# Vector-engine step bookkeeping after the x/conformer projection loop, and placement of the last conformer channel block's taps in the A-branch/SSD loop

A Trainium2 kernel in raw Bass, reviewed for correctness before it was run.

## The reference

~~~python
import math
import jax, jax.numpy as jnp
from jax import lax
import numpy as np
D_MODEL = 1024
BATCH = 1
SEQ = 1024
DEPTH = 1
CHUNK = 64
N_META = 16
SSD_PAD = (-N_META) % CHUNK
D_MIX = 2 * D_MODEL
D_A = D_MIX // 4
D_B = D_MIX // 2
D_C = D_MIX // 4
CONV_A_K = 3
SSM_HEAD_DIM = 64
SSM_HEADS = D_B // SSM_HEAD_DIM
SSM_GROUPS = 2
SSM_HPG = SSM_HEADS // SSM_GROUPS
SSM_STATE = 128
SSM_CONV_K = 4
CONF_K = 31
NORM_EPS = 1e-6
LN_EPS = 1e-5
IN_SIZES = [D_A, D_A, D_A, D_A,
            D_B, D_B, SSM_GROUPS * SSM_STATE, SSM_GROUPS * SSM_STATE, SSM_HEADS,
            D_C, D_C, D_C]
N_IN = int(sum(IN_SIZES))
IN_SPLITS = [int(v) for v in np.cumsum(IN_SIZES)[:-1]]
kernel_name = "hybrid_conv_ssd_conformer_trunk"
def rmsnorm(x, g):
    xf = x.astype(jnp.float32)
    y = xf * lax.rsqrt(jnp.mean(xf * xf, axis=-1, keepdims=True) + NORM_EPS)
    return (y * g.astype(jnp.float32)).astype(x.dtype)
def layernorm(x, g, b):
    xf = x.astype(jnp.float32)
    mu = jnp.mean(xf, axis=-1, keepdims=True)
    var = jnp.mean(jnp.square(xf - mu), axis=-1, keepdims=True)
    y = (xf - mu) * lax.rsqrt(var + LN_EPS)
    return (y * g.astype(jnp.float32) + b.astype(jnp.float32)).astype(x.dtype)
def causal_dwconv(x, w, b=None):
    k, c = w.shape
    out = lax.conv_general_dilated(
        x, w.astype(x.dtype).reshape(k, 1, c), window_strides=(1,), padding=[(k - 1, 0)],
        dimension_numbers=('NWC', 'WIO', 'NWC'), feature_group_count=c)
    if b is not None:
        out = out + b.astype(x.dtype)
    return out
def ssd_scan(x, b_mat, c_mat, dt_raw, dt_bias, a_log, d_skip):
    in_dtype = x.dtype
    f32 = jnp.float32
    bsz, l, _ = x.shape
    dt = jax.nn.softplus(dt_raw.astype(f32) + dt_bias.astype(f32))
    a = -jnp.exp(a_log.astype(f32))
    xg = x.astype(f32).reshape(bsz, l, SSM_GROUPS, SSM_HPG, SSM_HEAD_DIM)
    dtg = dt.reshape(bsz, l, SSM_GROUPS, SSM_HPG)
    xdt = xg * dtg[..., None]
    da = dtg * a.reshape(SSM_GROUPS, SSM_HPG)
    bm = b_mat.astype(f32).reshape(bsz, l, SSM_GROUPS, SSM_STATE)
    cm = c_mat.astype(f32).reshape(bsz, l, SSM_GROUPS, SSM_STATE)
    def front_pad(t):
        return jnp.pad(t, [(0, 0), (SSD_PAD, 0)] + [(0, 0)] * (t.ndim - 2))
    xdt, da, bm, cm = front_pad(xdt), front_pad(da), front_pad(bm), front_pad(cm)
    lp = l + SSD_PAD
    nc = lp // CHUNK
    xdt = xdt.reshape(bsz, nc, CHUNK, SSM_GROUPS, SSM_HPG, SSM_HEAD_DIM)
    bm = bm.reshape(bsz, nc, CHUNK, SSM_GROUPS, SSM_STATE)
    cm = cm.reshape(bsz, nc, CHUNK, SSM_GROUPS, SSM_STATE)
    da = da.reshape(bsz, nc, CHUNK, SSM_GROUPS, SSM_HPG).transpose(0, 3, 4, 1, 2)
    a_cum = jnp.cumsum(da, axis=-1)
    causal = jnp.tril(jnp.ones((CHUNK, CHUNK), dtype=bool))
    seg = a_cum[..., :, None] - a_cum[..., None, :]
    decay = jnp.exp(jnp.where(causal, seg, -jnp.inf))
    cb = jnp.einsum('bclgn,bcsgn->bcgls', cm, bm)
    y_diag = jnp.einsum('bcgls,bgecls,bcsgep->bclgep', cb, decay, xdt)
    decay_states = jnp.exp(a_cum[..., -1:] - a_cum)
    states = jnp.einsum('bclgn,bgecl,bclgep->bcgepn', bm, decay_states, xdt)
    chunk_decay = jnp.exp(a_cum[..., -1])
    def step(carry, inp):
        st, dec = inp
        new = carry * dec[..., None, None] + st
        return new, carry
    init = jnp.zeros((bsz, SSM_GROUPS, SSM_HPG, SSM_HEAD_DIM, SSM_STATE), f32)
    _, prev = lax.scan(step, init, (jnp.moveaxis(states, 1, 0), jnp.moveaxis(chunk_decay, 3, 0)))
    prev = jnp.moveaxis(prev, 0, 1)
    y_off = jnp.einsum('bclgn,bcgepn,bgecl->bclgep', cm, prev, jnp.exp(a_cum))
    y = (y_diag + y_off).reshape(bsz, lp, SSM_GROUPS, SSM_HPG, SSM_HEAD_DIM)[:, SSD_PAD:]
    y = y + xg * d_skip.astype(f32).reshape(SSM_GROUPS, SSM_HPG)[..., None]
    return y.reshape(bsz, l, D_B).astype(in_dtype)
def hybrid_mixer(h, w_in, w_out, conv_a_w, ssm_conv_w, ssm_conv_b, dt_bias, a_log, d_skip,
                 ssm_norm_g, conf_conv_w, conf_conv_b, conf_ln_g, conf_ln_b):
    proj = jnp.einsum('bld,dn->bln', h, w_in.astype(h.dtype))
    (a_b, a_c, a_x, a_z, b_z, b_x, b_bm, b_cm, b_dt, c_a, c_g, c_z) = jnp.split(proj, IN_SPLITS, axis=-1)
    y_a = a_b * causal_dwconv(a_c * a_x, conv_a_w) * jax.nn.silu(a_z)
    xbc = jax.nn.silu(causal_dwconv(jnp.concatenate([b_x, b_bm, b_cm], axis=-1), ssm_conv_w, ssm_conv_b))
    xs, bs, cs = jnp.split(xbc, [D_B, D_B + SSM_GROUPS * SSM_STATE], axis=-1)
    y_b = ssd_scan(xs, bs, cs, b_dt, dt_bias, a_log, d_skip)
    y_b = rmsnorm(y_b * jax.nn.silu(b_z), ssm_norm_g)
    u = c_a * jax.nn.sigmoid(c_g)
    u = causal_dwconv(u, conf_conv_w, conf_conv_b)
    u = layernorm(u, conf_ln_g, conf_ln_b)
    y_c = jax.nn.silu(u) * jax.nn.silu(c_z)
    y = jnp.concatenate([y_a, y_b, y_c], axis=-1)
    return jnp.einsum('blm,md->bld', y, w_out.astype(y.dtype))
def setup_inputs(seed: int = 0) -> dict:
    key = jax.random.key(seed)
    ks = jax.random.split(key, 20)
    f32 = jnp.float32
    x = jax.random.normal(ks[0], (BATCH, SEQ, D_MODEL), f32)
    meta = jax.random.normal(ks[1], (N_META, D_MODEL), f32)
    pre_g = 1.0 + 0.05 * jax.random.normal(ks[2], (DEPTH, D_MODEL), f32)
    post_g = 1.0 + 0.05 * jax.random.normal(ks[3], (DEPTH, D_MODEL), f32)
    w_in = jax.random.normal(ks[4], (DEPTH, D_MODEL, N_IN), f32) * D_MODEL ** -0.5
    w_out = jax.random.normal(ks[5], (DEPTH, D_MIX, D_MODEL), f32) * D_MIX ** -0.5
    conv_a_w = jax.random.normal(ks[6], (DEPTH, CONV_A_K, D_A), f32) * CONV_A_K ** -0.5
    n_xbc = D_B + 2 * SSM_GROUPS * SSM_STATE
    ssm_conv_w = jax.random.normal(ks[7], (DEPTH, SSM_CONV_K, n_xbc), f32) * SSM_CONV_K ** -0.5
    ssm_conv_b = 0.02 * jax.random.normal(ks[8], (DEPTH, n_xbc), f32)
    dt0 = jnp.exp(jax.random.uniform(ks[9], (DEPTH, SSM_HEADS), f32, math.log(1e-3), math.log(1e-1)))
    dt_bias = dt0 + jnp.log(-jnp.expm1(-dt0))
    a_log = jnp.log(jax.random.uniform(ks[10], (DEPTH, SSM_HEADS), f32, 1.0, 16.0))
    d_skip = 1.0 + 0.1 * jax.random.normal(ks[11], (DEPTH, SSM_HEADS), f32)
    ssm_norm_g = 1.0 + 0.05 * jax.random.normal(ks[12], (DEPTH, D_B), f32)
    conf_conv_w = jax.random.normal(ks[13], (DEPTH, CONF_K, D_C), f32) * CONF_K ** -0.5
    conf_conv_b = 0.02 * jax.random.normal(ks[14], (DEPTH, D_C), f32)
    conf_ln_g = 1.0 + 0.05 * jax.random.normal(ks[15], (DEPTH, D_C), f32)
    conf_ln_b = 0.02 * jax.random.normal(ks[16], (DEPTH, D_C), f32)
    return {"x": x, "meta": meta, "pre_g": pre_g, "post_g": post_g, "w_in": w_in, "w_out": w_out,
            "conv_a_w": conv_a_w, "ssm_conv_w": ssm_conv_w, "ssm_conv_b": ssm_conv_b,
            "dt_bias": dt_bias, "a_log": a_log, "d_skip": d_skip, "ssm_norm_g": ssm_norm_g,
            "conf_conv_w": conf_conv_w, "conf_conv_b": conf_conv_b,
            "conf_ln_g": conf_ln_g, "conf_ln_b": conf_ln_b}
def reference(x, meta, pre_g, post_g, w_in, w_out, conv_a_w, ssm_conv_w, ssm_conv_b,
              dt_bias, a_log, d_skip, ssm_norm_g, conf_conv_w, conf_conv_b, conf_ln_g, conf_ln_b):
    bsz = x.shape[0]
    meta_b = jnp.broadcast_to(meta.astype(x.dtype)[None], (bsz, N_META, D_MODEL))
    h = jnp.concatenate([meta_b, x], axis=1)
    for i in range(DEPTH):
        m = hybrid_mixer(rmsnorm(h, pre_g[i]), w_in[i], w_out[i], conv_a_w[i], ssm_conv_w[i],
                         ssm_conv_b[i], dt_bias[i], a_log[i], d_skip[i], ssm_norm_g[i],
                         conf_conv_w[i], conf_conv_b[i], conf_ln_g[i], conf_ln_b[i])
        h = h + rmsnorm(m, post_g[i])
    return h[:, N_META:]
_drawn_inputs = setup_inputs
def setup_inputs(seed=0):
    import zlib
    import numpy as np
    out = dict(_drawn_inputs(seed))
    spreads = {}
    factors = {'ssm_conv_b': 3.322,
     'conf_conv_b': 8.0,
     'conf_ln_g': 5.828,
     'conf_ln_b': 27.045,
     'ssm_norm_g': 3.367}
    for name, (base, spread) in spreads.items():
        noise = np.random.default_rng([zlib.crc32(name.encode()), seed]).standard_normal(out[name].shape)
        drawn = base * np.exp(spread * noise) if base else spread * noise
        out[name] = __import__('jax').numpy.asarray(drawn.astype(out[name].dtype))
    for name, factor in factors.items():
        out[name] = (out[name] * factor).astype(out[name].dtype)
    return out
~~~

## The kernel before

This version deadlocked:

~~~text
DeadlockException: Deadlock detected!
simulate(): machine quiescent with 17 timeline(s) still parked — deadlock:
  core 0 I-2034: parked on SemWait { wait: SyncWait { sync_type: semaphore, id: 117, ant_name: Some("wlo_done"), wait_mode: sem_ge_imm, wait_value: Some(21), wait_reg: None }, receive_overhead_ns: 12 }
  core 0 I-216: parked on SemWait { wait: SyncWait { sync_type: semaphore, id: 150, ant_name: Some("scan_done"), wait_mode: sem_ge_imm, wait_value: Some(1), wait_reg: None }, receive_overhead_ns: 0 }
  core 0 I-3965: parked on SemWait { wait: SyncWait { sync_type: semaphore, id: 120, ant_name: Some("dve_step"), wait_mode: sem_ge_imm, wait_value: Some(175), wait_reg: None }, receive_overhead_ns: 7 }
  core 0 I-3967: parked on DeviceAcquire { device: Engine { engine: DVE, component: WAIT_STAGE }, role: OTHER, parts: DeviceParts { mask: 65535, mode: 0 } }
  core 0 I-3969: parked on DeviceAcquire { device: Engine { engine: DVE, component: WAIT_STAGE }, role: OTHER, parts: DeviceParts { mask: 65535, mode: 0 } }
  core 0 I-3971: parked on DeviceAcquire { device: Engine { engine: DVE, component: WAIT_STAGE }, role: OTHER, parts: DeviceParts { mask: 65535, mode: 0 } }
  core 0 I-3973: parked on DeviceAcquire { device: Engine { engine: DVE, component: WAIT_STAGE }, role: OTHER, parts: DeviceParts { mask: 65535, mode: 0 } }
  core 0 I-3975: parked on DeviceAcquire { device: Engine { engine: DVE, component: WAIT_STAGE }, role: OTHER, parts: DeviceParts { mask: 65535, mode: 0 } }
[cut]
~~~

Parts that the change does not touch are left out, as marked.

~~~python
from contextlib import ExitStack
import concourse.bass as bass
from concourse import mybir
ALU = mybir.AluOpType
ACT = mybir.ActivationFunctionType
F32 = mybir.dt.float32
F32R = mybir.dt.float32r
P = 128
D = 1024
META = 16
SEQ = 1024
L = META + SEQ
KD = D // P
TOK = SEQ // P
D_A = D_C = 512
D_B = 1024
N_A, N_B, N_C = D_A // P, D_B // P, D_C // P
N_Y = N_A + N_B + N_C
HEADS, HD = 16, 64
GROUPS = 2
HPG = HEADS // GROUPS
GT = N_B // GROUPS
KA, KS, KC = 3, 4, 31
HALF = 512
NORM_EPS, LN_EPS = 1e-6, 1e-5
FULL = [(0, 348), (348, 346), (694, 346)]
REAL = [(META, HALF), (META + HALF, HALF)]
CREDIT = 1
# ... lines 29 to 45 left out
PH_FIRST = Phase(None, 1, [0, 1, 2], [FULL] * 3)
PH_XC = Phase(PH_FIRST, 3, [0, 1, 2, 0, 1], [FULL] * 5)
PH_X3 = Phase(PH_XC, 1, [0, 1, 2], [FULL] * 3)
PH_AS = Phase(PH_X3, 4, [0, 1, 0, 1], [FULL, FULL, REAL, REAL], [0, 1, 2, 0, 1, 2, 0, 1, 2, 3])
PH_Z0 = Phase(PH_AS, 1, [0, 1, 2], [REAL] * 3)
PH_Z = Phase(PH_Z0, 3, [0, 1, 2], [REAL] * 3)
PH_OUT = Phase(PH_Z, 2, [0, 1, 2, 0, 1, 0, 2, 1], [[]] * 8)
BY_TOKEN = (6, 7)
N_TILES = PH_OUT.tile(2, 0)
N_CHUNKS = PH_OUT.chunk0
OUT_K = [4, 5, 6, 7, 8, 9, 10, 11, 0, 1, 2, 3, 12, 13, 14, 15]
PRM = {}
# ... lines 58 to 61 left out
N_PRM = sum(n for _, n in PRM.values())
def hybrid_mixer_kernel(nc, xT, x, w_tiles, params, post_g, acum_dram, out):
    ctx = ExitStack()
    BASE = 288
# ... lines 66 to 71 left out
    PAD_C = KC - 1 - META
    U_STRIDE = (PAD_C + L + 7) // 8 * 8
    U_BEFORE = 3 * U_STRIDE - 3 * SEQ
    U = o
    YA = U + U_BEFORE
    XBC = U + 4 * U_STRIDE
    YC = XBC + 12 * L
    u4 = at("u4", U, [P, 4 * U_STRIDE])
    y_a = at("y_a", YA, [P, N_A, SEQ])
    xbc = at("xbc", XBC, [P, 12, L])
    y_c = at("y_c", YC, [P, N_C, SEQ])
    lo_a = at("lo_a", YA, [P, N_A, SEQ], F32R)
    lo_b = at("lo_b", XBC, [P, N_B, L], F32R)
    lo_c = at("lo_c", YC, [P, N_C, SEQ], F32R)
    z_c = at("z_c", XBC + N_B * L, [P, N_C, SEQ])
    part = at("part", XBC + N_B * L, [P, TOK, HALF])
    o = YC + N_C * SEQ
    w_raw = at("w_raw", o, [P, 3, 1024])
    w_lo = at("w_lo", o, [P, 3, 1024], F32R)
# ... lines 91 to 108 left out
    W = o
# ... lines 110 to 114 left out
    NDT = (TOK + 1) * HEADS
# ... lines 116 to 129 left out
    PAD_A = KA - 1
# ... lines 131 to 136 left out
    sqs = at("sqs", W + 3072, [P, SEQ])
    csq = at("csq", W + 4096, [P, N_C, SEQ])
    diag_c = at("diag_c", W + 8192, [P, TOK, P])
    ob = at("ob", W, [P, TOK, D])
# ... lines 141 to 144 left out
    ps = ctx.enter_context(nc.psum_tensor("ps", [P, 8, HALF], F32))
# ... lines 146 to 148 left out
    def sem(name):
        return ctx.enter_context(nc.semaphore(name))
# ... lines 151 to 162 left out
    meta_ready = sem("meta_ready")
    ssm_conv, ssm_silu, u_done, conf_done = map(sem, ("ssm_conv", "ssm_silu", "u_done", "conf_done"))
    e_in, ea_in = [sem("e_in0"), sem("e_in1")], sem("ea_in")
    staged, seg_done, exp_done, ea_exp = map(sem, ("staged", "seg_done", "exp_done", "ea_exp"))
# ... lines 167 to 196 left out
    def _(eng):
# ... lines 198 to 205 left out
        def next_w(ph, i, p):
            eng.wait_ge(in_done, ph.chunk(i, ph.first(p)))
            last = p + 1 == len(ph.slots)
            load_w(0 if last else ph.slots[p + 1], ph.tile(i, p + 1))
# ... lines 210 to 288 left out
    def _(eng):
# ... lines 290 to 378 left out
        with eng.Fori(0, PH_AS.rounds) as j:
# ... lines 380 to 425 left out
            for q in range(2):
                a, w = REAL[q]
                evac(ph, j, 8 + q, t1[:, a - META:a - META + w], ACT.Silu)
        for n in range(N_C):
            eng.wait_ge(cmid_done, n + 1)
            act(csq[:, n, :], y_c[:, n, :], ACT.Square).then_inc(csq_done, 1)
# ... lines 432 to 445 left out
        gate_z(PH_Z0, 0, 0, 2)
        for n in range(N_C):
            eng.wait_ge(cnorm_done, n + 1)
            act(y_c[:, n, :], y_c[:, n, :], ACT.Silu, scale=prm_col("ln_g", n), bias=prm_col("ln_b", n)).then_inc(csilu_done, 1)
# ... lines 450 to 505 left out
    def _(eng):
# ... lines 507 to 515 left out
        def chunk(ph, i, p, q, bank, a, w):
            if q == ph.first(p):
                eng.wait_ge(wlo_done, ph.tile(i, p) + 1)
# ... lines 519 to 593 left out
        with eng.Fori(0, PH_AS.rounds) as j:
# ... lines 595 to 628 left out
            tile(PH_AS, j, 3, [lambda: scan(m + 1, 0), lambda: scan(m + 1, 1)])
        eng.wait_ge(conf_done, 3 + PH_AS.rounds)
        eng.wait_ge(st_done, 2 * TOK + 1)
        eng.wait_ge(y_done, CREDIT + 2 * TOK)
        for h in range(2):
            for n in range(N_C):
                last = mm(ps[:, bX + h, :], ones_c[:], y_c[:, n, HALF * h:HALF * (h + 1)], start=(n == 0), stop=(n == N_C - 1))
        last.then_inc(cmean_done, 1)
        tile(PH_Z0, 0, 0)
        tile(PH_Z0, 0, 1)
        eng.wait_ge(csq_done, N_C)
        for t in range(TOK):
            for n in range(N_C):
                last = mm(ps[:, bX, t:t + 1], csq[:, n, P * t:P * (t + 1)], ones_c[:, 0:1], start=(n == 0), stop=(n == N_C - 1))
        last.then_inc(cvar_done, 1)
        tile(PH_Z0, 0, 2)
# ... lines 645 to 655 left out
        eng.wait_ge(in_evac, N_CHUNKS)
        eng.wait_ge(cnorm_done, N_C)
        with eng.Fori(0, 2) as h:
            def out_products(n, kk, t, opens=False, closes=False):
# ... lines 660 to 663 left out
                mm(ps[:, t, :], yh, lo, start=False, stop=False)
                return mm(ps[:, t, :], y_rest(k, P * t, P), hi, start=False, stop=closes)
            for n in range(BY_TOKEN[0]):
                eng.wait_ge(wlo_done, PH_OUT.tile(h, n) + 1)
                for kk in range(2):
                    opens, closes = (n, kk) in ((0, 0), (4, 0)), (n, kk) == (3, 1)
                    eng.wait_ge(ylo_done, 2 * n + kk + 1)
                    for t in range(TOK):
                        if opens:
                            if n == 0:
                                if t == bX:
                                    eng.wait_ge(bsd_done, 1)
                                eng.wait_ge(sum_done, CREDIT + h * (t + 1))
                            else:
                                eng.wait_ge(part_done, 8 * h + t + 1)
                        last = out_products(n, kk, t, opens, closes)
                        if closes:
                            last.then_inc(pass_done, 1)
                        elif kk == 1 and t == TOK - 1:
                            last.then_inc(out_done, 1)
            eng.wait_ge(wlo_done, PH_OUT.tile(h, BY_TOKEN[1]) + 1)
            eng.wait_ge(ylo_done, N_Y)
            for t in range(TOK):
                for n in BY_TOKEN:
                    for kk in range(2):
                        last = out_products(n, kk, t, closes=(n, kk) == (BY_TOKEN[1], 1))
                last.then_inc(pass_done, 1)
    @block.vector
    def _(eng):
        class Steps:
            def __init__(self):
                self.done, self.i, self.per, self.n = 0, None, 0, 0
            def enter(self, i, per):
                self.done, self.i, self.per, self.n = self.done + self.n, i, per, 0
            def leave(self, rounds):
                assert self.n == self.per, (self.n, self.per)
                self.done, self.i, self.n = self.done + rounds * self.per, None, 0
            def value(self, n=None):
                v = self.done + (self.n if n is None else n)
                return v if self.i is None else self.i * self.per + v
        steps = Steps()
        def step(ins):
            ins.then_inc(dve_step, 1)
            steps.n += 1
        def after(n=None):
            eng.wait_ge(dve_step, steps.value(n))
        def rest_w(slot, tile):
            eng.wait_ge(whi_done, tile + 1)
            eng.tensor_tensor(w_lo[:, slot, :], w_raw[:, slot, :], w_hi[:, slot, :].bitcast(F32), ALU.subtract).then_inc(wlo_done, 1)
        def rest_next(ph, i, p):
            rest_w(ph.slots[p + 1] if p + 1 < len(ph.slots) else 0, ph.tile(i, p + 1))
        for n, s in enumerate((y_done, xd_done, ssm_conv, ya_done, ab_done, zb_done, sum_done)):
            eng.memset(credits[:, n:n + 1], 0.0).then_inc(s, 1)
        def inverse(n):
            r = r_in[:, 3 * n:3 * n + 3]
            eng.wait_ge(sd_done, n + 1)
            step(eng.reciprocal(r, r))
            if n:
                eng.wait_ge(rbc_done, n)
            after()
            eng.tensor_tensor(diag_in[:], ident[:].unsqueeze(1).broadcast_to([P, 3, P]),
                              r.unsqueeze(2).broadcast_to([P, 3, P]), ALU.mult).then_inc(diag_done, 1)
        def normal(n):
            a, w = FULL[n]
            eng.wait_ge(rbc_done, n + 1)
            for k in range(KD):
                last = eng.scalar_tensor_tensor(x_in[:, k, a:a + w], x_in[:, k, a:a + w], prm_col("pre_g", k), ps[:, 4 + n, 0:w],
                                                ALU.mult, ALU.mult)
            last.then_inc(hn_done, 1)
        def rest_in(n):
            a, w = FULL[n]
            eng.wait_ge(hhi_done, n + 1)
            eng.tensor_tensor(h_lo[:, :, a:a + w], x_in[:, :, a:a + w], h_hi[:, :, a:a + w].bitcast(F32),
                              ALU.subtract).then_inc(h_ready, 1)
        eng.wait_ge(prm_in, 16)
        eng.wait_ge(consts, 10)
        rest_w(0, 0)
        inverse(0)
        normal(0)
        inverse(1)
        rest_in(0)
        normal(1)
        rest_w(1, 1)
        rest_w(2, 2)
        rest_in(1)
        inverse(2)
        normal(2)
        rest_in(2)
        for b in range(3):
            step(eng.memset(xr[b][:, 0:KS - 1], 0.0))
        for n in range(N_C):
            step(eng.memset(u4[:, U_STRIDE * n:U_STRIDE * n + PAD_C], 0.0))
        def gated(evacuated, n):
            eng.wait_ge(in_evac, evacuated)
            u = u4[:, bass.ds(n * U_STRIDE + PAD_C, L)]
            eng.tensor_tensor(u, u, sg[:], ALU.mult).then_inc(u_done, 1)
            eng.wait_ge(u_done, n + 1)
        rest_w(0, PH_XC.tile0)
        gated(PH_XC.chunk0, 0)
        eng.wait_ge(dtT_done, 1)
        eng.wait_ge(consts, 10)
        step(eng.tensor_copy(sp[0][0:META, 0:HEADS], ps[0:META, bO, 0:HEADS]))
        eng.tensor_copy(sp[0][:, HEADS:NDT], ps[:, bO, HEADS:NDT]).then_inc(dt_abs, 1)
        eng.wait_ge(dt_abs, 1)
        after()
        step(eng.tensor_scalar(sp[5][:], sp[0][:], 0.0, None, ALU.max))
        eng.wait_ge(dt_act, 1)
        step(eng.tensor_scalar(sp[1][:], sp[2][:], 2.0, None, ALU.add))
        after()
        step(eng.reciprocal(sp[1][:], sp[1][:]))
        after()
        step(eng.tensor_tensor(sp[1][:], sp[1][:], sp[2][:], ALU.mult))
        after()
        step(eng.tensor_tensor(sp[2][:], sp[1][:], sp[1][:], ALU.mult))
        after()
        step(eng.tensor_scalar(sp[3][:], sp[2][:], 1.0 / 15, None, ALU.mult))
        for c in (13, 11, 9, 7, 5, 3):
            after()
            step(eng.scalar_tensor_tensor(sp[3][:], sp[3][:], 1.0 / c, sp[2][:], ALU.add, ALU.mult))
        after()
        step(eng.scalar_tensor_tensor(sp[3][:], sp[3][:], 1.0, sp[1][:], ALU.add, ALU.mult))
        after()
        dt_all = dts[:, 0].rearrange("p c h -> p (c h)")
        step(eng.scalar_tensor_tensor(dt_all, sp[3][:], 2.0, sp[5][:], ALU.mult, ALU.add))
        after()
        eng.wait_ge(dt_act, 2)
        eng.scalar_tensor_tensor(sp[3][:].rearrange("p (c h) -> p c h", h=HEADS), dts[:, 0], -1.0,
                                 a_neg[:].unsqueeze(1).broadcast_to([P, TOK + 1, HEADS]), ALU.mult, ALU.mult).then_inc(dt_ready, 1)
        XC_TAPS = 28
        AS_TAPS = (KC - 3) // PH_AS.rounds
        conf_at = [0, 0, 0, 0]
        def conf_tap(i, k, conf_w):
            dst = odd[:] if k % 2 else y_c[:, bass.ds(i, 1), :].rearrange("p o l -> p (o l)")
            src = u4[:, bass.ds(i * U_STRIDE + k, SEQ)]
            after(conf_at[k % 2])
            if k == 0:
                step(eng.tensor_scalar(dst, src, conf_w[:, 0:1], conf_w[:, KC:KC + 1], ALU.mult, ALU.add))
            elif k == 1:
                step(eng.tensor_scalar(dst, src, conf_w[:, 1:2], None, ALU.mult))
            else:
                step(eng.scalar_tensor_tensor(dst, src, conf_w[:, k:k + 1], dst, ALU.mult, ALU.add))
            conf_at[k % 2] = steps.n
        def late_tap(r, k):
            w = prm_col("conf_w", r * (KC + 1), KC + 1)
            dst, src = y_c[:, r, :], u4[:, U_STRIDE * r + k:U_STRIDE * r + k + SEQ]
            after(conf_at[r])
            if k == 0:
                ins = eng.tensor_scalar(dst, src, w[:, 0:1], w[:, KC:KC + 1], ALU.mult, ALU.add)
            else:
                ins = eng.scalar_tensor_tensor(dst, src, w[:, k:k + 1], dst, ALU.mult, ALU.add)
            if k == KC - 1:
                ins.then_inc(conf_done, 1)
            else:
                step(ins)
                conf_at[r] = steps.n
        ssm_at = [0]
        def ssm_start(ph, i, r, n):
            eng.wait_ge(in_evac, ph.chunk(i, 3 * n + 3))
            eng.wait_ge(ssm_silu, CREDIT + 3 * r)
        def ssm_tap(n, k, ssm_w):
            dst, src, w = acc[n][:], xr[n][:, k:k + L], ssm_w[:, n * (KS + 1):(n + 1) * (KS + 1)]
            after(ssm_at[0])
            if k == 0:
                step(eng.tensor_scalar(dst, src, w[:, 0:1], w[:, KS:KS + 1], ALU.mult, ALU.add))
            elif k < KS - 1:
                step(eng.scalar_tensor_tensor(dst, src, w[:, k:k + 1], dst, ALU.mult, ALU.add))
            else:
                eng.scalar_tensor_tensor(dst, src, w[:, k:k + 1], dst, ALU.mult, ALU.add).then_inc(ssm_conv, 1)
            ssm_at[0] = steps.n
        XC_STEPS = 3 + XC_TAPS + 3 * (KS - 1)
        with eng.Fori(0, PH_XC.rounds) as i:
            steps.enter(i, XC_STEPS)
            ph = PH_XC
            step(eng.tensor_copy(cur_conf[:], prm[:, bass.ds(i * (KC + 1) + PRM["conf_w"][0], KC + 1)]))
            eng.wait_ge(ssm_conv, CREDIT + 3 * i)
            step(eng.tensor_copy(cur_ssm[:], prm[:, bass.ds(i * (3 * (KS + 1)) + PRM["ssm_w"][0], 3 * (KS + 1))]))
            conf_at[0:2] = [steps.n, steps.n]
            ssm_at[0] = steps.n
            for k in range(0, 3):
                conf_tap(i, k, cur_conf)
            rest_next(ph, i, 0)
            for k in range(3, 8):
                conf_tap(i, k, cur_conf)
            for n in range(3):
                ssm_start(ph, i, i, n)
                for k in range(KS):
                    ssm_tap(n, k, cur_ssm)
                    conf_tap(i, 8 + KS * n + k, cur_conf)
                    if k == 1:
                        rest_next(ph, i, n + 1)
            for k in range(20, 24):
                conf_tap(i, k, cur_conf)
            rest_next(ph, i, 4)
            for k in range(24, XC_TAPS):
                conf_tap(i, k, cur_conf)
            after()
            yc = y_c[:, bass.ds(i, 1), :].rearrange("p o l -> p (o l)")
            step(eng.tensor_tensor(yc, yc, odd[:], ALU.add))
            gated(ph.chunk(i, 15), i + 1)
        steps.leave(PH_XC.rounds)
        conf_at[:] = [steps.n] * N_C
        ssm_w = prm_col("ssm_w", 9 * (KS + 1), 3 * (KS + 1))
        ph = PH_X3
        for k in range(2):
            late_tap(3, k)
            late_tap(k, XC_TAPS)
        rest_next(ph, 0, 0)
        eng.wait_ge(cum_done, 1)
        flat = [dts[:, n].rearrange("p c h -> p (c h)") for n in range(4)]
        eng.tensor_copy(flat[1], ps[:, bX, 0:NDT]).then_inc(cum_copied, 1)
        step(eng.tensor_copy(flat[3], ps[:, bX, 256:256 + NDT]))
        eng.wait_ge(cum_copied, 1)
        after()
        eng.tensor_tensor(flat[2], flat[3], flat[1], ALU.subtract).then_inc(diff_done, 1)
        late_tap(3, 2)
        late_tap(2, XC_TAPS)
        eng.wait_ge(cumT_done, 1)
        eng.tensor_copy(acum_rows[:], ps[0:HEADS, bS:bS + 2, :].rearrange("p b c -> p (b c)")).then_inc(rows_ready, 1)
        eng.wait_ge(dec_done, 2)
        step(eng.tensor_tensor(dt_dec[0:META, :], dts[0:META, 0, 0, :], dts[0:META, 2, 0, :], ALU.mult))
        ssm_start(ph, 0, 3, 0)
        for k in range(KS):
            ssm_tap(0, k, ssm_w)
            if k < 3:
                late_tap(k, XC_TAPS + 1)
            if k == 1:
                rest_next(ph, 0, 1)
        ssm_start(ph, 0, 3, 1)
        for k in range(KS):
            ssm_tap(1, k, ssm_w)
            if k < 3:
                late_tap(k, XC_TAPS + 2)
        eng.wait_ge(turn_done, CREDIT)
        eng.tensor_copy(b_meta[:].rearrange("p g n -> p (g n)"), ps[0:META, bO, 0:2 * P]).then_inc(meta_ready, 1)
        for g in range(GROUPS):
            eng.tensor_tensor(xdt0[:, HPG * g:HPG * (g + 1), :], ps[0:META, bB + g, :].rearrange("p (h d) -> p h d", d=HD),
                              dt_dec[0:META, HPG * g:HPG * (g + 1)].unsqueeze(2).broadcast_to([META, HPG, HD]),
                              ALU.mult).then_inc(meta_ready, 1)
        rest_next(ph, 0, 2)
        ssm_start(ph, 0, 3, 2)
        for k in range(KS):
            ssm_tap(2, k, ssm_w)
        eng.wait_ge(scan_done, CREDIT)
        eng.tensor_copy(state[:].rearrange("p h d -> p (h d)"), banks(bS, 2)).then_inc(st_done, 1)
        AS_STEPS = 2 * (1 + GROUPS * (1 + 3)) + 1 + (KA - 1) + 1 + (AS_TAPS - 1)
        with eng.Fori(0, PH_AS.rounds) as j:
            steps.enter(j, AS_STEPS)
            ph = PH_AS
            m = j * 2
            def segs(m, g):
                eng.wait_ge(e_in[g], m * 16 + 16)
                for h in range(HPG):
                    ins = eng.tensor_scalar(e[g][:, h, :], e[g][:, h, :], cur_dt[:, 1, HPG * g + h:HPG * g + h + 1], 0.0,
                                            ALU.subtract, ALU.min)
                ins.then_inc(seg_done, 1)
            def prepare(m, g):
                if g == 0:
                    eng.wait_ge(turn_done, CREDIT + m * GROUPS + 1)
                    eng.tensor_tensor(b_cb[:], ps[:, bB, :].rearrange("p (a c) -> p a c", a=4), mask4[:], ALU.mult).then_inc(bcb_done, 1)
                eng.wait_ge(turn_done, CREDIT + m * GROUPS + g + 1)
                hs = slice(HPG * g, HPG * (g + 1))
                eng.tensor_tensor(xd[g][:], ps[:, bX, :].rearrange("p (h d) -> p h d", d=HD),
                                  cur_dt[:, 0, hs].unsqueeze(2).broadcast_to([P, HPG, HD]), ALU.mult).then_inc(xd_done, 1)
                eng.wait_ge(xd_done, CREDIT + m * GROUPS + g + 1)
                step(eng.tensor_tensor(xdd[g][:], xd[g][:], cur_dt[:, 2, hs].unsqueeze(2).broadcast_to([P, HPG, HD]), ALU.mult))
                eng.wait_ge(exp_done, m * GROUPS + g + 1)
                eng.wait_ge(bcb_done, m + 1)
                eng.tensor_tensor(e[g][:], e[g][:], b_cb[:, 2 + g, :].unsqueeze(1).broadcast_to([P, HPG, P]), ALU.mult).then_inc(m_done, 1)
            def current(m):
                eng.wait_ge(st_done, m * GROUPS + 1)
                step(eng.tensor_copy(cur_dt[:], dts[:, :, bass.ds(m + 1, 1), :].rearrange("p a o h -> p a (o h)")))
                after()
            def finish(m, g):
                eng.wait_ge(scan_done, CREDIT + m * GROUPS + g + 1)
                if g == 0:
                    eng.wait_ge(ea_exp, m + 1)
                step(eng.tensor_tensor(ytmp[:], ps[:, bO, :].rearrange("p (t l) -> p t l", t=GT), ea[:, GT * g:GT * (g + 1), :], ALU.mult))
                st = state[:, HPG * g:HPG * (g + 1), :]
                step(eng.tensor_tensor(st, st, cur_dt[:, 3, HPG * g:HPG * (g + 1)].unsqueeze(2).broadcast_to([P, HPG, HD]), ALU.mult))
                after()
                step(eng.tensor_tensor(ytmp[:], ytmp[:], ps[:, bY, :].rearrange("p (t l) -> p t l", t=GT), ALU.add))
                eng.tensor_tensor(st, st, ps[:, bS, :].rearrange("p (h d) -> p h d", d=HD), ALU.add).then_inc(st_done, 1)
                after()
                for t in range(GT):
                    dst = xbc[:, GT * g + t, bass.ds(m * P + META, P)]
                    ins = eng.scalar_tensor_tensor(dst, dst, prm_col("d_skip", GT * g + t), ytmp[:, t, :],
                                                   ALU.mult, ALU.add)
                ins.then_inc(y_done, 1)
            def last_conf(k0, k1):
                dst = y_c[:, 3, :]
                for k in range(k0, k1):
                    if k == 0:
                        step(eng.tensor_copy(cur_conf[:, 0:AS_TAPS], prm[:, bass.ds(j * AS_TAPS + (PRM["conf_w"][0] + 3 * (KC + 1) + 3), AS_TAPS)]))
                        eng.wait_ge(conf_done, j + 3)
                        conf_at[3] = steps.n
                    after(conf_at[3])
                    ins = eng.scalar_tensor_tensor(dst, u4[:, bass.ds(j * AS_TAPS + (3 * U_STRIDE + 3 + k), SEQ)],
                                                   cur_conf[:, k:k + 1], dst, ALU.mult, ALU.add)
                    if k == AS_TAPS - 1:
                        ins.then_inc(conf_done, 1)
                    else:
                        step(ins)
                        conf_at[3] = steps.n
            current(m)
            segs(m, 0)
            segs(m, 1)
            rest_next(ph, j, 0)
            prepare(m, 0)
            prepare(m, 1)
            last_conf(0, 2)
            rest_next(ph, j, 1)
            finish(m, 0)
            finish(m, 1)
            current(m + 1)
            segs(m + 1, 0)
            segs(m + 1, 1)
            rest_next(ph, j, 2)
            step(eng.tensor_copy(cur_a[:, 0:KA], prm[:, bass.ds(j * KA + PRM["conv_a"][0], KA)]))
            eng.wait_ge(in_evac, ph.chunk(j, 6))
            s = META - PAD_A
            eng.tensor_tensor(t1[:, 0:PAD_A + SEQ], t1[:, 0:PAD_A + SEQ], t2[:, s:L], ALU.mult).then_inc(au_done, 1)
            prepare(m + 1, 0)
            prepare(m + 1, 1)
            last_conf(2, 4)
            ya = y_a[:, bass.ds(j, 1), :].rearrange("p o l -> p (o l)")
            eng.wait_ge(au_done, j + 1)
            after()
            step(eng.tensor_scalar(ya, t1[:, 0:SEQ], cur_a[:, 0:1], None, ALU.mult))
            after()
            step(eng.scalar_tensor_tensor(ya, t1[:, 1:1 + SEQ], cur_a[:, 1:2], ya, ALU.mult, ALU.add))
            after()
            eng.scalar_tensor_tensor(ya, t1[:, 2:2 + SEQ], cur_a[:, 2:3], ya, ALU.mult, ALU.add).then_inc(aconv_done, 1)
            rest_next(ph, j, 3)
            eng.wait_ge(in_evac, ph.chunk(j, 8))
            eng.wait_ge(aconv_done, j + 1)
            eng.tensor_tensor(ya, ya, t2[:, META:L], ALU.mult).then_inc(ab_done, 1)
            last_conf(4, AS_TAPS)
            finish(m + 1, 0)
            finish(m + 1, 1)
            eng.wait_ge(in_evac, ph.chunk(j, 10))
            eng.wait_ge(ab_done, CREDIT + j + 1)
            eng.tensor_tensor(ya, ya, t1[:, 0:SEQ], ALU.mult).then_inc(ya_done, 1)
        steps.leave(PH_AS.rounds)
        eng.wait_ge(cmean_done, 1)
        for n in range(N_C):
            eng.tensor_tensor(y_c[:, n, :], y_c[:, n, :], banks(bX, 2), ALU.subtract).then_inc(cmid_done, 1)
        eng.memset(sqs[:], 0.0).then_inc(sqs_done, 1)
        def gate(ph, i, r):
            for p in range(2):
                rest_next(ph, i, p)
                eng.wait_ge(in_evac, ph.chunk(i, 2 * p + 2))
                yb = xbc[:, bass.ds(2 * r + p, 1), META:L].rearrange("p o l -> p (o l)")
                eng.tensor_tensor(yb, yb, zt[p][:], ALU.mult).then_inc(zb_done, 1)
                eng.wait_ge(zb_done, CREDIT + 2 * r + p + 1)
                eng.wait_ge(sqs_done, CREDIT + 2 * r + p)
                step(eng.tensor_tensor(sqb[:], yb, yb, ALU.mult))
                after()
                eng.tensor_tensor(sqs[:], sqs[:], sqb[:], ALU.add).then_inc(sqs_done, 1)
        gate(PH_Z0, 0, 0)
        eng.wait_ge(csd_done, 1)
        step(eng.reciprocal(r_c[:], r_c[:]))
        after()
        eng.tensor_tensor(diag_c[:], ident[:].unsqueeze(1).broadcast_to([P, TOK, P]),
                          r_c[:].unsqueeze(2).broadcast_to([P, TOK, P]), ALU.mult).then_inc(cdiag_done, 1)
        rest_next(PH_Z0, 0, 2)
        eng.wait_ge(crbc_done, 1)
        for n in range(N_C):
            eng.tensor_tensor(y_c[:, n, :], y_c[:, n, :], banks(bY, 2), ALU.mult).then_inc(cnorm_done, 1)
        with eng.Fori(0, PH_Z.rounds) as j:
            steps.enter(j, 2)
            gate(PH_Z, j, j + 1)
            rest_next(PH_Z, j, 2)
        steps.leave(PH_Z.rounds)
        def rest(n):
            k = OUT_K[n]
            eng.wait_ge(yhi_done, n + 1)
            eng.scalar_tensor_tensor(y_rest(k), y_f32(k), prm_col("gain", k), y_hi[:, k, :].bitcast(F32),
                                     ALU.mult, ALU.subtract).then_inc(ylo_done, 1)
        def out_w(n):
            rest_w(PH_OUT.slots[n % 8], PH_OUT.tile0 + n)
        rest(0)
        rest(1)
        for n in range(1, 4):
            out_w(n)
            rest(2 * n)
            rest(2 * n + 1)
            if n == 1:
                eng.wait_ge(bsd_done, 1)
                eng.reciprocal(r_b[:], r_b[:]).then_inc(rb_done, 1)
        for n in range(8, 12):
            rest(n)
        for n in range(N_C):
            eng.wait_ge(csilu_done, n + 1)
            eng.tensor_tensor(y_c[:, n, :], y_c[:, n, :], z_c[:, n, :], ALU.mult).then_inc(yc_done, 1)
            rest(12 + n)
        def add_branches(h, t):
            eng.wait_ge(pass_done, 2 * TOK * h + TOK + t + 1)
            eng.wait_ge(part_done, TOK * h + t + 1)
            if TOK * h + t >= 2:
                eng.wait_ge(ssq_done, TOK * h + t - 1)
            eng.tensor_tensor(branches[t % 2][:], ps[:, t, :], part[:, t, :], ALU.add).then_inc(sum_done, 1)
            eng.wait_ge(sum_done, CREDIT + TOK * h + t + 1)
            eng.tensor_tensor(ob[:, t, HALF * h:HALF * (h + 1)], branches[t % 2][:], pg[:, HALF * h:HALF * (h + 1)],
                              ALU.mult).then_inc(scaled_done, 1)
        def finish_rows(t):
            r = r_out[:, t:t + 1]
            eng.wait_ge(osd_done, t + 1)
            step(eng.reciprocal(r, r))
            eng.wait_ge(x_tm_in[t // (TOK // 2)], 16)
            eng.wait_ge(scaled_done, TOK + t + 1)
            after()
            eng.scalar_tensor_tensor(ob[:, t, :], ob[:, t, :], r, x_tm[:, t, :], ALU.mult, ALU.add).then_inc(fin_done, 1)
        eng.wait_ge(pg_in, 16)
        for h in range(2):
            for n in range(1 if h else 4, 8):
                out_w(8 * h + n)
            for t in range(TOK):
                add_branches(h, t)
                if h == 0 and t == 3:
                    out_w(8)
                if h == 1 and t >= 1:
                    finish_rows(t - 1)
        finish_rows(TOK - 1)
    ctx.close()
def kernel(**inputs):
    import numpy as np
    import concourse.bacc as bacc
    from concourse import mybir as mb
    from concourse.bass_utils import run_bass_kernel_spmd
    f = {k: np.asarray(v) for k, v in inputs.items()}
    x = np.ascontiguousarray(f["x"])
    tokens = np.concatenate([f["meta"], x[0]], axis=0)
    x_cm = np.ascontiguousarray(tokens.T.reshape(KD, P, L).transpose(1, 0, 2))
    w_in = f["w_in"][0]
    a_b, a_c, a_x, a_z, b_z, b_x, _, _, dt, c_a, c_g, c_z = (
        0, 512, 1024, 1536, 2048, 3072, 4096, 4352, 4608, 4624, 5136, 5648)
    cols = [c_g, dt, c_a]
    for i in range(4):
        cols += [b_x + P * (3 * i + n) for n in range(3)]
        if i < 3:
            cols += [c_g + P * (i + 1), c_a + P * (i + 1)]
    for j in range(4):
        cols += [a + P * j for a in (a_c, a_x, a_b, a_z)]
    for j in range(4):
        cols += [b_z + P * (2 * j), b_z + P * (2 * j + 1), c_z + P * j]
    tiles = [w_in[:, c:c + P].reshape(KD, P, P).transpose(1, 0, 2).reshape(P, KD * P) for c in cols]
    w_out = f["w_out"][0]
    for h in range(2):
        for n in range(8):
            ks = OUT_K[2 * n:2 * n + 2]
            tiles.append(np.concatenate([w_out[P * k:P * (k + 1), HALF * h:HALF * (h + 1)] for k in ks], axis=1))
    w_tiles = np.ascontiguousarray(np.stack(tiles))
    def chan(a):
        a = np.asarray(a)
        t = a.shape[-1] // P
        return a.reshape(-1, t, P).transpose(2, 1, 0).reshape(P, -1)
    params = np.zeros((P, N_PRM), np.float32)
    def put(name, value):
        at, n = PRM[name]
        params[:, at:at + n] = value
    put("pre_g", chan(f["pre_g"][0]))
    put("ssm_w", chan(np.concatenate([f["ssm_conv_w"][0], f["ssm_conv_b"]])))
    put("conf_w", chan(np.concatenate([f["conf_conv_w"][0], f["conf_conv_b"]])))
    put("ln_g", chan(f["conf_ln_g"][0]))
    put("ln_b", chan(f["conf_ln_b"][0]))
    put("gain", 1.0)
    at = PRM["gain"][0] + N_A
    params[:, at:at + N_B] = chan(f["ssm_norm_g"][0])
    put("d_skip", np.repeat(f["d_skip"][0], HD).reshape(N_B, P).T)
    put("a_log", np.broadcast_to(f["a_log"][0], (P, HEADS)))
    put("conv_a", chan(f["conv_a_w"][0]))
    params[0:HEADS, PRM["dt_bias"][0]] = f["dt_bias"][0]
    put("norm_eps", NORM_EPS)
    put("ln_eps", LN_EPS)
    arrays = {"xT_dram": x_cm, "x_dram": x, "w_dram": w_tiles, "params_dram": params,
              "post_g_dram": np.ascontiguousarray(f["post_g"][0])}
    nc = bacc.Bacc("TRN2", target_bir_lowering=False, num_devices=1, dynamic_dma_scratch_size=1024)
    aps = [nc.dram_tensor(k, v.shape, mb.dt.from_np(v.dtype), kind="ExternalInput").ap() for k, v in arrays.items()]
    acum = nc.dram_tensor("acum_dram", (HEADS, SEQ), mb.dt.float32, kind="Internal").ap()
    out = nc.dram_tensor("out_dram", x.shape, mb.dt.from_np(x.dtype), kind="ExternalOutput").ap()
    hybrid_mixer_kernel(nc, *aps, acum, out)
    r = run_bass_kernel_spmd(nc, [arrays], core_ids=[0])
    return r.results[0]["out_dram"]
~~~

## The change

The kernel spreads the 31-tap conformer convolution over the Vector engine's idle time: three channel blocks run mainly in the `PH_XC` loop, and the fourth runs seven taps per trip of the `PH_AS` loop. The change rebases the SSM tap marker `ssm_at` with the conformer markers when the `PH_XC` loop is left. It also issues all seven taps of a trip before that trip's `y_a` row is written and adds a `conf_done` wait there, because `y_a` shares memory with `u4`.

~~~diff
--- before.py
+++ after.py
@@ -860,9 +860,9 @@
             yc = y_c[:, bass.ds(i, 1), :].rearrange("p o l -> p (o l)")
             step(eng.tensor_tensor(yc, yc, odd[:], ALU.add))
             gated(ph.chunk(i, 15), i + 1)
         steps.leave(PH_XC.rounds)
-        conf_at[:] = [steps.n] * N_C
+        conf_at[:], ssm_at[0] = [steps.n] * N_C, steps.n
         ssm_w = prm_col("ssm_w", 9 * (KS + 1), 3 * (KS + 1))
         ph = PH_X3
         for k in range(2):
             late_tap(3, k)
@@ -976,18 +976,20 @@
             finish(m, 1)
             current(m + 1)
             segs(m + 1, 0)
             segs(m + 1, 1)
+            last_conf(2, 4)
             rest_next(ph, j, 2)
             step(eng.tensor_copy(cur_a[:, 0:KA], prm[:, bass.ds(j * KA + PRM["conv_a"][0], KA)]))
             eng.wait_ge(in_evac, ph.chunk(j, 6))
             s = META - PAD_A
             eng.tensor_tensor(t1[:, 0:PAD_A + SEQ], t1[:, 0:PAD_A + SEQ], t2[:, s:L], ALU.mult).then_inc(au_done, 1)
             prepare(m + 1, 0)
             prepare(m + 1, 1)
-            last_conf(2, 4)
+            last_conf(4, AS_TAPS)
             ya = y_a[:, bass.ds(j, 1), :].rearrange("p o l -> p (o l)")
             eng.wait_ge(au_done, j + 1)
+            eng.wait_ge(conf_done, j + 4)
             after()
             step(eng.tensor_scalar(ya, t1[:, 0:SEQ], cur_a[:, 0:1], None, ALU.mult))
             after()
             step(eng.scalar_tensor_tensor(ya, t1[:, 1:1 + SEQ], cur_a[:, 1:2], ya, ALU.mult, ALU.add))
@@ -996,9 +998,8 @@
             rest_next(ph, j, 3)
             eng.wait_ge(in_evac, ph.chunk(j, 8))
             eng.wait_ge(aconv_done, j + 1)
             eng.tensor_tensor(ya, ya, t2[:, META:L], ALU.mult).then_inc(ab_done, 1)
-            last_conf(4, AS_TAPS)
             finish(m + 1, 0)
             finish(m + 1, 1)
             eng.wait_ge(in_evac, ph.chunk(j, 10))
             eng.wait_ge(ab_done, CREDIT + j + 1)
~~~

## The check

The check is the build for the chip, then a run in the instruction-level simulator with its race detector on. The run must end, and the outputs must be finite and agree with the reference within bounds. The ways it can end:

A. it passes
B. a data race: two accesses to the same memory (SBUF, PSUM or DRAM) that nothing orders, a PSUM bank conflict among them
C. a semaphore race: a wait that different increments can meet, or an increment or clear that is not ordered with a wait and can change what the wait sees
D. deadlock or hang: instructions wait on each other for ever, whether the build finds the cycle, the simulator stops, or the run times out
E. NaN or inf turns up in an output or on the way
F. wrong values: finite, but they differ from the reference by more than the check allows
G. a read of memory that was never written or still holds another tile's data, or an access out of bounds
H. the build refuses the kernel: no space, an operand or instruction that the hardware rules do not allow, or a check of the builder such as low-precision accumulation
I. the chip stops the program with an error

## The review, before the run

**Old stop.** The Vector queue was parked on `dve_step` >= 175.
- Steps before `PH_XC`: 3 reciprocals, 7 memsets and 15 in the softplus chain, so 25.
- `XC_STEPS` = 3 + 28 + 9 = 40, and three trips bring `steps.done` to 145.
- The last `ssm_tap` in the loop left `ssm_at[0]` = 2 + 8 + 7 + 7 + 6 = 30.
- The first `ssm_tap` of `PH_X3` therefore waited for 145 + 30 = 175, with only eight more steps issued. This matches the trace exactly.

With `conf_at[:], ssm_at[0] = [steps.n] * N_C, steps.n`, the wait is 145, already met. The next tap waits for step 9 of `PH_X3`, which also covers the `dt_dec` write (step 8) that `xdt0` reads.

The Tensor queue's wait `wlo_done` >= 21 is the third `PH_X3` tile (3 + 15 + 3). It is released by `rest_next(ph, 0, 1)` inside those taps.

**`y_a` over `u4`.** `U_STRIDE` = 1056 and `U_BEFORE` = 96, so `y_a` row 3 starts at `U` + 3168 = `U` + 3·`U_STRIDE`, the first column of `u4` block 3. Rows 0 to 2 end there and cover only blocks 0 to 2, whose taps finish in `PH_X3`. In trip 3 the `ya` write must follow all reads of block 3.
- The old order left taps 4 to 6 after that write. Now `last_conf(4, AS_TAPS)` precedes it.
- Taps 0 to 5 are steps and `after()` covers them. Tap 6 increments `conf_done`, covered by `eng.wait_ge(conf_done, j + 4)`. The Trainium skill's VectorE page warns that queue order alone does not make same-engine dependences safe, so this wait matters.

**`conf_done` counts.** Three increments come from `late_tap(k, XC_TAPS + 2)`, then one per trip. At tap 0 of trip j the count is j + 3; after tap 6 it is j + 4. The Tensor engine's `3 + PH_AS.rounds` = 7 is the total.

**Step total.** `AS_STEPS` = 2·(1 + 8) + 1 + 2 + 1 + 6 = 28. Recounting `current`, `prepare`, `finish`, `cur_a`, two `ya` steps, the `cur_conf` copy and six taps gives 28, so the assertion holds.

**`cur_conf` reuse.** The reload sits before `wait_ge(conf_done, j + 3)`, but the previous trip already waited for the same value before its `ya` work. Safe.

**New cycles.** `last_conf` waits only on `dve_step` and `conf_done`, both raised by earlier Vector instructions. Cross-engine waits and increments such as `au_done`, `aconv_done` and `ab_done` keep their relative order, so the move adds no cross-engine edge.

**Indices and values.** Four trips of seven taps give taps 3 to 30. The source offset `j * AS_TAPS + 3 * U_STRIDE + 3 + k` ends at 4222, inside 4224. The weight offset skips three blocks of 32 and three taps. Bias is added once, at tap 0 of `late_tap`. The regrouping changes no arithmetic order in block 3.

**Later phases, visible side.**
- `st_done` ends at 17 and `y_done` at `CREDIT` + 16, as the Tensor engine expects.
- `gate` makes two steps per trip, matching `enter(j, 2)`.
- `sqs_done` gets its credit from the memset.
- `out_w` covers output tiles 1 to 15, and tile 0 comes from the last `rest_next(PH_Z, j, 2)`.
- `pass_done`, `part_done` and `scaled_done` indices agree for both halves.

**Least trust.** The handover from `PH_X3` to `PH_AS` and everything behind it: the previous run never reached it. The buffer layout above `W`, the `e` loads and the Scalar engine's evacuation waits are not shown. A missing wait where the SSD buffers may replace the convolution buffers would appear first as a race. `ytmp` reuse between `finish` calls also depends on an unseen `y_done` wait or on in-order completion.

Chances: A 0.64, B 0.12, C 0.02, D 0.10, E 0.02, F 0.06, G 0.02, H 0.02, I 0.00.

Forecast: A

## The result

The version passed the check.

## Why

**Where the earlier version stopped.** The trace decides this part. It shows a wait parked on `dve_step` >= 175, with the five entries printed after it queued at the Vector engine's wait stage.

The count of steps gives that number:
- Before `PH_XC` there are 3 reciprocals, 7 memsets and 15 steps in the softplus chain, so 25.
- `XC_STEPS` is 3 + 28 + 9 = 40, and three trips bring `steps.done` to 145.
- `ssm_at[0]` still held 30, the marker left by the last `ssm_tap` inside the loop body. Outside the loop, `after(30)` means 145 + 30 = 175.

In code order the waiter is the first `ssm_tap` of `PH_X3`. Only eight steps of `PH_X3` precede it, so `dve_step` could reach 153. Every further step lies behind it on the same queue, so the Vector engine waited for itself.

The park on `wlo_done` >= 21 fits as a consequence. The third `PH_X3` tile is number 3 + 15 + 3 = 21, and its `rest_next(ph, 0, 1)` also stands behind that tap.

**What the rebase does.** `conf_at[:], ssm_at[0] = [steps.n] * N_C, steps.n` sets the marker to 0 relative to the new base. The wait becomes 145, which the loop's own steps satisfy. After that first tap the marker is 9, so the next `ssm_tap` also covers `dt_dec`, which is step 8. Rebasing only `conf_at` is the small slip, and the earlier run shows its cost.

**`y_a` row 3 over `u4` block 3.** `U_STRIDE` is 1056 and `U_BEFORE` is 96. Row 3 of `y_a` starts at `U` + 96 + 3072 = `U` + 3168, the first column of block 3. Rows 0 to 2 end there.

In the trip with j = 3, all seven taps must read block 3 before `ya` is written. The new code issues `last_conf(4, AS_TAPS)` first. `after()` then covers the six taps counted by `step`. Tap 6 increments `conf_done` instead, and `eng.wait_ge(conf_done, j + 4)` covers it.

The old order put taps 4 to 6 after the `ya` writes. In that trip they would have read `y_a` data, giving wrong values or an unordered access. This was not run, because the earlier version stopped first.

**Counts.** `conf_done` gets three increments from the late taps and one per trip. It is j + 3 at tap 0 of trip j and j + 4 after tap 6, and it ends at 7, which the Tensor engine waits for as `3 + PH_AS.rounds`. A wait for j + 5 in the same place would have parked the Vector queue on its own later tap (not run).

`AS_STEPS` stays 28, because taps were moved and none was added. The assertion in `leave` checks this at build.

**No new cycle.** `last_conf` waits only on `dve_step` and `conf_done`. Both are raised by earlier Vector instructions.

**`cur_conf`.** The reload in the next trip follows the `conf_done` wait of the trip before, so tap 6 has finished reading the old weights.

**Not settled.** No run separates the two edits, so whether the rebase alone would have passed is unknown. Whether the detector would object without the `conf_done` wait was not run. The pass does not say which line orders `ytmp` between two `finish` calls, nor which hidden lines guard the buffers above `W`.

## On a chip

The pass leaves open how far ScalarE's results on silicon, such as the `Silu` calls, differ from the simulator's. The Trainium skill's "ScalarE: Activation LUTs" page describes them as piecewise cubic fits held to a per-function error budget. Nothing shown measures this kernel on a chip.

## The review in hindsight

The forecast was right. The deciding step was "The first `ssm_tap` of `PH_X3` therefore waited for 145 + 30 = 175", which reproduced the traced value exactly and showed that the rebase removes it. The second useful step was locating row 3 of `y_a` at the first column of `u4` block 3, which explains why the taps had to move and why `conf_done` is waited for beside `after()`.

One real flaw: the review supported that wait with "queue order alone does not make same-engine dependences safe". The VectorE measurements it relies on are of read-after-write. Here tap 6 reads `u4` and a later instruction writes over it, which is write-after-read. The wait is sound ordering, but neither that page nor any run shows that leaving it out would fail.

The review also left `ytmp` reuse open between "an unseen `y_done` wait" and in-order completion. The check raised no objection there, which does not show which line orders it.

## What to carry to other kernels

When a step counter is rebased at the end of a loop, list every saved marker and rebase all of them. A stale marker can become a wait for steps that lie behind the waiter on its own queue. When a trace gives a semaphore value, rebuild it from the code: an exact match points to the line.

When two tensors share memory, compute where each row falls, and make sure that a wait or an explicit drain puts the overwriting instruction after every earlier reader. The last reader may raise a different semaphore from the rest.
